# A change to a kernel

A Trainium2 kernel in Tile for eight cores. Each change is traced through the code before it is run; then its result is given, and at the end why.

## The inputs

From the reference program:

~~~python
D_MODEL = 1024
BATCH = 1
SEQ = 2048
DEPTH = 1
ATTN_HEADS = 8
ATTN_KV_HEADS = 2
ATTN_HEAD_DIM = 64
WINDOW = 128
DN_HEADS = 4
DN_KEY_DIM = 128
DN_VALUE_DIM = 128
CONV_WIDTH = 4
CHUNK = 64
D_FF = 4 * D_MODEL
LN_EPS = 1e-5
RMS_EPS = 1e-6
DEEPNORM_ALPHA = (2 * DEPTH) ** 0.25
DEEPNORM_BETA = (8 * DEPTH) ** -0.25
ATTN_Q_W = ATTN_HEADS * ATTN_HEAD_DIM
ATTN_KV_W = ATTN_KV_HEADS * ATTN_HEAD_DIM
DN_QK_W = DN_HEADS * DN_KEY_DIM
DN_V_W = DN_HEADS * DN_VALUE_DIM
DN_CONV_W = 2 * DN_QK_W + DN_V_W
GATE_W = 2 * D_MODEL
SPLIT_POINTS = (
    ATTN_Q_W,
    ATTN_Q_W + ATTN_KV_W,
    ATTN_Q_W + 2 * ATTN_KV_W,
    ATTN_Q_W + 2 * ATTN_KV_W + DN_CONV_W,
    ATTN_Q_W + 2 * ATTN_KV_W + DN_CONV_W + DN_V_W,
    ATTN_Q_W + 2 * ATTN_KV_W + DN_CONV_W + DN_V_W + DN_HEADS,
    ATTN_Q_W + 2 * ATTN_KV_W + DN_CONV_W + DN_V_W + 2 * DN_HEADS,
)
IN_WIDTH = ATTN_Q_W + 2 * ATTN_KV_W + DN_CONV_W + DN_V_W + 2 * DN_HEADS + GATE_W
~~~

The reference program's inputs, by name, type and shape, before any split over the cores:

~~~text
x: bfloat16 [1, 2048, 1024]
w_in: bfloat16 [1, 1024, 4872]
conv_w: bfloat16 [1, 4, 1536]
attn_sinks: bfloat16 [1, 8]
dn_a_log: bfloat16 [1, 4]
dn_dt_bias: bfloat16 [1, 4]
dn_norm_w: bfloat16 [1, 128]
w_attn_out: bfloat16 [1, 512, 1024]
w_dn_out: bfloat16 [1, 512, 1024]
w_out: bfloat16 [1, 1024, 1024]
ln1_g: bfloat16 [1, 1024]
ln1_b: bfloat16 [1, 1024]
w_up: bfloat16 [1, 1024, 4096]
w_down: bfloat16 [1, 4096, 1024]
ln2_g: bfloat16 [1, 1024]
ln2_b: bfloat16 [1, 1024]
~~~

## The kernel

This version passes the check below. Parts that the changes do not touch are left out, as marked.

~~~python
import numpy as np
import ml_dtypes
import concourse.bass as bass
from concourse import mybir
from concourse.kernels.custom_comms.mesh import tile_mesh_allgather_device
from concourse.libnrt import PhysicalAddress, get_dma_mask_from_physical, logical_to_physical_core_id
BF = mybir.dt.bfloat16
F32 = mybir.dt.float32
I32 = mybir.dt.int32
AF = mybir.ActivationFunctionType
ALU = mybir.AluOpType
AX = mybir.AxisListType
ALPHA = 2.0 ** 0.25
GROUPS = [list(range(8))]
LEVELS = [1, 2, 4, 8, 16, 32, 64]
def input_shard_spec():
    return {}
def _consts():
    r = np.arange(128)[:, None]
    c = np.arange(128)[None, :]
    cols = []
    cols.append((r <= c).astype(np.float32))
    cols.append((r > c).astype(np.float32))
    for b in LEVELS:
        same = (r // (2 * b)) == (c // (2 * b))
        cols.append((same & ((r // b) % 2 == 1) & ((c // b) % 2 == 0)).astype(np.float32))
    q = np.arange(128)[:, None]
    kj = np.arange(256)[None, :]
    cols.append(np.where((kj > q) & (kj <= q + 128), 0.0, -1e30))
    return np.ascontiguousarray(np.concatenate(cols, axis=1).astype(ml_dtypes.bfloat16))
def kernel(tc, ins, outs):
    nc = tc.nc
    V, S, T, G = nc.vector, nc.scalar, nc.tensor, nc.gpsimd
# ... lines 34 to 36 left out
    win_d = ins["w_in"][0].rearrange("(k p) n -> p k n", p=128)
# ... lines 38 to 43 left out
    with ExitStack() as es:
        cst = es.enter_context(tc.tile_pool(name="cst", bufs=1))
        wp = es.enter_context(tc.tile_pool(name="wp", bufs=7))
        pp = es.enter_context(tc.tile_pool(name="pp", bufs=2, space=bass.MemoryType.PSUM))
        def ps(shape, dt=F32, tag="c"):
            return pp.tile(shape, dt, name="ps" + tag, tag=tag, bufs=4 if tag == "c" else 2)
        def wload(src, k, n, split=0):
            w = wp.tile([128, 4096], BF, name="wch", tag="w")
            wv = w[:, : k * n].rearrange("p (k n) -> p k n", k=k)
            if split:
                for c in range(split):
                    nn = n // split
                    nc.sync.dma_start(out=wv[:, :, c * nn:(c + 1) * nn], in_=src[:, :, c * nn:(c + 1) * nn])
            else:
                nc.sync.dma_start(out=wv, in_=src)
            return wv
        cpool = es.enter_context(ExitStack())
        xown = cst.tile([128, 2, 1024], BF, name="xown")
        mix = cpool.enter_context(tc.tile_pool(name="mix", bufs=1))
        tmp = cpool.enter_context(tc.tile_pool(name="tmp", bufs=3))
        every = mix.tile([128, 8, 1024], BF, name="every")
        def b2(name, shape=(128, 1024)):
            return tmp.tile(list(shape), BF, name=name, tag="b2", bufs=5)
        def q2(name, shape=(128, 1024)):
            return tmp.tile(list(shape), BF, name=name, tag="q2", bufs=3)
        def p1(name, shape):
            return tmp.tile(list(shape), BF, name=name, tag="p1", bufs=3)
        xh = b2("xh")
        cw = mix.tile([48, 128], BF, name="cw")
        wba = mix.tile([128, 8, 8], BF, name="wba")
        sm = mix.tile([128, 4 + 4 + 8 + 128], BF, name="sm")
        xr = x_d[bass.ds(pid * 256, 256), :].rearrange("(t p) d -> p t d", p=128)
        nc.scalar.dma_start(out=cw[:], in_=ins["conv_w"][0].rearrange("k (t p) -> (k t) p", p=128))
        nc.sync.dma_start(out=xown[:, 0, :], in_=xr[:, 0, :])
        nc.sync.dma_start(out=xown[:, 1, :], in_=xr[:, 1, :])
        nc.sync.dma_start(out=xh[:], in_=x_d[bass.ds(((pid + 7) % 8) * 256 + 128, 128), :])
        nc.sync.dma_start(out=wba[:], in_=win_d[:, :, 2816:2824])
        wk = wload(win_d[:, :, 1280:1792], 8, 512, split=2)
        nc.scalar.dma_start(out=sm[:, 0:4], in_=ins["dn_a_log"][0].partition_broadcast(128))
        nc.scalar.dma_start(out=sm[:, 4:8], in_=ins["dn_dt_bias"][0].partition_broadcast(128))
        cn = _consts()
        ctab = cst.tile([128, cn.shape[1]], BF, name="ctab")
        cd = nc.inline_tensor(cn, name="ctab_const")
        nc.sync.dma_start(out=ctab[:], in_=cd[:, :])
        wv_ = wload(win_d[:, :, 1792:2304], 8, 512)
        wg = [None] * 4
        def load_gate(ci):
            wg[ci] = wload(win_d[:, :, 2824 + ci * 512:2824 + (ci + 1) * 512], 8, 512)
        wq = wload(win_d[:, :, 768:1280], 8, 512)
        nc.sync.dma_start(out=sm[:, 8:16], in_=ins["attn_sinks"][0].partition_broadcast(128))
        nc.sync.dma_start(out=sm[:, 16:144], in_=ins["dn_norm_w"][0].partition_broadcast(128))
        wkv = wload(win_d[:, :, 512:768], 8, 256)
        waq = wp.tile([128, 8, 4, 2, 64], BF, name="waq", tag="w")
        for gg in (0, 1):
            for k in range(8):
                nc.sync.dma_start(out=waq[:, k, :, gg, :], in_=win_d[:, k, gg * 256:(gg + 1) * 256].rearrange("p (j d) -> p j d", j=4))
        load_gate(2)
        load_gate(3)
        wz = wload(win_d[:, :, 2304:2816], 8, 512)
        load_gate(0)
        load_gate(1)
        wao = wload(wao_d, 4, 1024)
        lnw = cst.tile([128, 2, 1024], BF, name="lnw")
        for i, nme in enumerate(("ln1_g", "ln1_b")):
            nc.sync.dma_start(out=lnw[:, i, :], in_=ins[nme][0].partition_broadcast(128))
        wdn = wload(wdn_d, 4, 1024)
        wo = [wload(wo_d[:, :, hf * 512:(hf + 1) * 512], 8, 512) for hf in (0, 1)]
        U = ctab[:, 0:128]
        SL = ctab[:, 128:256]
        LM = [ctab[:, 256 + 128 * i:384 + 128 * i] for i in range(7)]
        bm1 = ctab[:, 256 + 896:256 + 896 + 256]
        ones = cst.tile([128, 128], BF, name="ones")
        V.memset(ones[:], 1.0)
        ident = cst.tile([128, 128], BF, name="ident")
        G.memset(ident[:], 0.0)
        G.affine_select(out=ident[:], in_=ident[:], compare_op=ALU.not_equal, fill=1.0, base=0,
                        pattern=[[-1, 128]], channel_multiplier=1)
        ftab = cst.tile([128, 8], F32, name="ftab")
        V.memset(ftab[:], 1.0)
        V.memset(ftab[:, 0:1], 0.0)
        flag = cst.tile([128, 1], F32, name="flag")
        V.tensor_copy(out=flag[:], in_=ftab[:, bass.ds(pid, 1)])
        p = ps([128, 4, 128], tag="f")
        for i in range(8):
            T.matmul(p[:], lhsT=ones[:], rhs=ones[:].unsqueeze(1).to_broadcast([128, 4, 128]), start=True, stop=True)
        epsT = cst.tile([128, 1], F32, name="epsT")
        V.memset(epsT[:], 1e-5 / ALPHA ** 2)
        warm = cst.tile([128, 1], F32, name="warm")
        ea = mix.tile([128, 4], F32, name="ea")
        S.activation(out=ea[:], in_=sm[:, 0:4], func=AF.Exp)
        S.activation(out=warm[:], in_=ea[:, 0:1], func=AF.Softplus)
        p = ps([128, 48], BF)
        T.transpose(p[:], cw[:], ident[0:48, 0:48])
        cwT = mix.tile([128, 48], F32, name="cwT")
        V.tensor_copy(out=cwT[:], in_=p[:])
        def diag(tile_i, j):
            return every[:, 0:4, :].rearrange("p a b -> p (a b)").rearrange("p (n s) -> p n s", s=128)[:, (tile_i - 4) * 4 + j, :]
        def mk_diag(ti):
            G.tensor_tensor(out=every[:, 0:4, :].rearrange("p a b -> p (a b)").rearrange("p (n s) -> p n s", s=128)[
                :, (ti - 4) * 4:(ti - 4) * 4 + 4, :], in0=ident[:].unsqueeze(1).to_broadcast([128, 4, 128]),
                in1=cwT[:].rearrange("p (j t) -> p j t", j=4)[:, :, ti:ti + 1].to_broadcast([128, 4, 128]), op=ALU.mult)
        for ti in range(4, 12):
            mk_diag(ti)
        xT = mix.tile([128, 8, 384], BF, name="xT")
# ... lines 148 to 156 left out
        V.tensor_scalar(out=xT[:, :, 0:128], in0=p[:], scalar1=flag[:], scalar2=None, op0=ALU.mult)
# ... lines 158 to 162 left out
        sp = mix.tile([128, 8], F32, name="sp")
        V.tensor_tensor(out=sp[:].rearrange("p (h t) -> p t h", t=2), in0=p[:, :, 4:8],
                        in1=sm[:, 4:8].unsqueeze(1).to_broadcast([128, 2, 4]), op=ALU.add)
        S.activation(out=sp[:], in_=sp[:], func=AF.Softplus)
        bt = mix.tile([128, 8], F32, name="bt")
        S.activation(out=bt[:].rearrange("p (h t) -> p t h", t=2), in_=p[:, :, 0:4], func=AF.Tanh, scale=0.5)
        beta = mix.tile([128, 8], F32, name="beta")
        V.tensor_scalar(out=beta[:], in0=bt[:], scalar1=0.5, scalar2=0.5, op0=ALU.mult, op1=ALU.add)
        beta2 = mix.tile([128, 8], F32, name="beta2")
        V.tensor_scalar(out=beta2[:], in0=bt[:], scalar1=0.25, scalar2=0.25, op0=ALU.mult, op1=ALU.add)
        g = mix.tile([128, 8], F32, name="g")
        V.scalar_tensor_tensor(out=g[:].rearrange("p (h t) -> p h t", t=2),
                               in0=sp[:].rearrange("p (h t) -> p h t", t=2), scalar=-1.0,
                               in1=ea[:].unsqueeze(2).to_broadcast([128, 4, 2]), op0=ALU.mult, op1=ALU.mult)
        ghl = mix.tile([128, 2, 8], BF, name="ghl")
        V.tensor_copy(out=ghl[:, 0, :], in_=g[:])
        V.tensor_tensor(out=ghl[:, 1, :], in0=g[:], in1=ghl[:, 0, :], op=ALU.subtract)
        p = ps([128, 24])
        for i, lt in enumerate((U, SL, ones[:])):
            for j in (0, 1):
                T.matmul(p[:, i * 8:(i + 1) * 8], lhsT=lt, rhs=ghl[:, j, :], start=(j == 0), stop=(j == 1))
        ex = mix.tile([128, 24], F32, name="ex")
        S.activation(out=ex[:], in_=p[:], func=AF.Exp)
        def bc(a):
            return a.unsqueeze(2).to_broadcast([128, 8, 128])
        def v4(a):
            return a.rearrange("p (u s) -> p u s", u=4)
        def conv_pe(w, wcol, tile_i, dst, tag, tag2):
# ... lines 191 to 194 left out
            raw = tmp.tile([128, 260], BF, name="raw")
# ... lines 196 to 199 left out
            th = tmp.tile([128, 256], F32, name="th", bufs=2)
            S.activation(out=th[:], in_=p[:], func=AF.Tanh, scale=0.5)
            V.scalar_tensor_tensor(out=dst, in0=th[:], scalar=1.0, in1=p[:], op0=ALU.add, op1=ALU.mult)
        def conv_tile(w, wcol, tile_i, dst):
# ... lines 204 to 207 left out
            raw = tmp.tile([128, 260], BF, name="raw")
            S.copy(out=raw[:, 0:259], in_=p[:])
            acc = tmp.tile([128, 256], F32, name="acc", bufs=2)
# ... lines 211 to 214 left out
            th = tmp.tile([128, 256], F32, name="th", bufs=2)
            S.activation(out=th[:], in_=acc[:], func=AF.Tanh, scale=0.5)
            V.scalar_tensor_tensor(out=dst, in0=th[:], scalar=1.0, in1=acc[:], op0=ALU.add, op1=ALU.mult)
        def rsqrt(dst, x, pool):
            n = x.shape[1]
            i0 = pool.tile([128, n], I32, name="rq_i")
            y = pool.tile([128, n], F32, name="rq_y")
            q = pool.tile([128, n], F32, name="rq_q")
            V.tensor_scalar(out=i0[:], in0=x.bitcast(I32), scalar1=1, scalar2=None, op0=ALU.logical_shift_right)
            V.tensor_scalar(out=y[:].bitcast(I32), in0=i0[:], scalar1=-1.0, scalar2=float(0x5F3759DF),
                            op0=ALU.mult, op1=ALU.add)
            for it in range(2):
                V.tensor_tensor(out=q[:], in0=y[:], in1=y[:], op=ALU.mult)
                V.scalar_tensor_tensor(out=q[:], in0=q[:], scalar=-0.5, in1=x, op0=ALU.mult, op1=ALU.mult)
                V.scalar_tensor_tensor(out=dst if it else y[:], in0=q[:], scalar=1.5, in1=y[:], op0=ALU.add, op1=ALU.mult)
        def ssq_tok(raw, dst, scalar, mul, al, eng, tag="c"):
            sq = al("sq")
            p = ps([128, 8], tag=tag)
            for h in range(4):
                rv = raw[:, h * 256:(h + 1) * 256]
                eng.tensor_tensor(out=sq[:, h * 256:(h + 1) * 256], in0=rv, in1=rv, op=ALU.mult)
            for u in range(7, -1, -1):
                T.matmul(p[:, u:u + 1], lhsT=un(sq, u), rhs=ones[:, 0:1], start=True, stop=True)
            V.tensor_scalar(out=dst, in0=p[:], scalar1=scalar, scalar2=mul, op0=ALU.add, op1=ALU.mult)
        def un(a, u):
            return a[:, u * 128:(u + 1) * 128]
        kT = mix.tile([128, 1024], BF, name="kT")
        for h in range(4):
            conv_pe(wk, h * 128, 4 + h, kT[:, h * 256:(h + 1) * 256], "f", "c")
        gS = tmp.tile([128, 1024], BF, name="gS", tag="g2", bufs=2)
        dm = b2("dm")
        for hf in (0, 1):
            sl = slice(hf * 512, (hf + 1) * 512)
            V.tensor_tensor(out=v4(gS[:, sl]), in0=SL.unsqueeze(1).to_broadcast([128, 4, 128]),
                            in1=ghl[:, 0, hf * 4:hf * 4 + 4].unsqueeze(2).to_broadcast([128, 4, 128]), op=ALU.mult)
            p = ps([128, 512], tag="a")
            T.matmul(p[:], lhsT=U, rhs=gS[:, sl], start=True, stop=True)
            S.activation(out=dm[:, sl], in_=p[:], func=AF.Exp)
        kss = mix.tile([128, 8], F32, name="kss")
        ssq_tok(kT, kss[:], 4e-6, 1.0, b2, V)
        br2 = mix.tile([128, 8], F32, name="br2")
        V.reciprocal(out=br2[:], in_=kss[:])
        V.tensor_tensor(out=br2[:], in0=br2[:], in1=beta[:], op=ALU.mult)
        beg = mix.tile([128, 8], F32, name="beg")
        V.tensor_tensor(out=beg[:], in0=br2[:], in1=ex[:, 0:8], op=ALU.mult)
        A = b2("A")
        for hf in (0, 1):
            sl = slice(hf * 512, (hf + 1) * 512)
            p = ps([128, 512])
            for i in range(4):
                u = hf * 4 + i
                T.matmul(un(p, i), lhsT=un(kT, u), rhs=un(kT, u), start=True, stop=True)
            for i in range(4):
                u = hf * 4 + i
                V.scalar_tensor_tensor(out=un(A, u), in0=un(p, i), scalar=br2[:, u:u + 1], in1=un(dm, u),
                                       op0=ALU.mult, op1=ALU.mult)
        R = mix.tile([128, 8, 2, 128], BF, name="R")
        kdec = mix.tile([128, 1024], BF, name="kdec")
        ktv = b2("ktv")
        p = ps([128, 8, 128], BF, tag="a")
        for u in range(8):
            T.transpose(p[:, u, :], un(kT, u), ident[:])
        S.copy(out=ktv[:].rearrange("p (u s) -> p u s", u=8), in_=p[:])
        idb = ident[:].unsqueeze(1).to_broadcast([128, 4, 128])
        def t1(name):
            return tmp.tile([128, 512], BF, name=name, tag="t1", bufs=10)
        TT = {}
        Tm, Tt = [None, None], [None, None]
        HF = (0, 1)
        for li, b in enumerate(LEVELS):
            am, W, P_, nTt, nTm = [0, 0], [0, 0], [0, 0], [0, 0], [None, None]
            for hf in HF:
                am[hf] = tmp.tile([128, 512], BF, name="am", tag="am", bufs=6)
                eng = V if li < 2 else G
                eng.tensor_tensor(out=v4(am[hf][:]), in0=v4(A[:, hf * 512:(hf + 1) * 512]),
                                  in1=LM[li].unsqueeze(1).to_broadcast([128, 4, 128]), op=ALU.mult)
            if li == 0:
                for hf in HF:
                    p = ps([128, 512], BF)
                    for i in range(4):
                        T.transpose(un(p, i), un(am[hf], i), ident[:])
                    nTt[hf] = t1("Tt")
                    V.tensor_tensor(out=v4(nTt[hf][:]), in0=idb, in1=v4(p[:]), op=ALU.subtract)
                    nTm[hf] = t1("Tm")
                    V.tensor_tensor(out=v4(nTm[hf][:]), in0=idb, in1=v4(am[hf][:]), op=ALU.subtract)
            else:
                for hf in HF:
                    p = ps([128, 512])
                    for i in range(4):
                        T.matmul(un(p, i), lhsT=un(am[hf], i), rhs=un(Tt[hf], i), start=True, stop=True)
                    W[hf] = t1("W")
                    V.tensor_tensor(out=v4(W[hf][:]), in0=idb, in1=v4(p[:]), op=ALU.subtract)
                for hf in HF:
                    p = ps([128, 512])
                    for i in range(4):
                        T.matmul(un(p, i), lhsT=un(Tm[hf], i), rhs=un(W[hf], i), start=True, stop=True)
                    nTt[hf] = t1("Tt")
                    S.copy(out=nTt[hf][:], in_=p[:])
                    if li < 6:
                        p = ps([128, 512])
                        for i in range(4):
                            T.matmul(un(p, i), lhsT=un(W[hf], i), rhs=un(Tm[hf], i), start=True, stop=True)
                        nTm[hf] = t1("Tm")
                        (S.copy if hf else V.tensor_copy)(out=nTm[hf][:], in_=p[:])
            Tm, Tt = nTm, nTt
        TT = {0: Tt[0], 1: Tt[1]}
        br = mix.tile([128, 8], F32, name="br")
        rsqrt(br[:], kss[:], mix)
        V.tensor_tensor(out=br[:], in0=br[:], in1=beta2[:], op=ALU.mult)
        vT = b2("vT")
        for h in range(4):
            conv_pe(wv_, h * 128, 8 + h, vT[:, h * 256:(h + 1) * 256], "a", "a")
        def Ttu(u):
            return un(TT[u // 4], u % 4)
        G.tensor_tensor(out=R[:, :, 1, :], in0=ktv[:].rearrange("p (u s) -> p u s", u=8), in1=bc(beg[:]), op=ALU.mult)
        G.tensor_tensor(out=kdec[:].rearrange("p (u s) -> p u s", u=8), in0=ktv[:].rearrange("p (u s) -> p u s", u=8),
                        in1=bc(ex[:, 8:16]), op=ALU.mult)
        for hf in (0, 1):
            p = ps([128, 4, 128], BF, tag="a")
            for i in range(4):
                T.transpose(p[:, i, :], un(vT, hf * 4 + i), ident[:])
            V.tensor_tensor(out=R[:, hf * 4:hf * 4 + 4, 0, :], in0=p[:],
                            in1=br[:, hf * 4:hf * 4 + 4].unsqueeze(2).to_broadcast([128, 4, 128]), op=ALU.mult)
        EI = b2("EI")
        G.tensor_tensor(out=EI[:].rearrange("p (u s) -> p u s", u=8), in0=ident[:].unsqueeze(1).to_broadcast([128, 8, 128]),
                        in1=bc(ex[:, 16:24]), op=ALU.mult)
        uw = mix.tile([128, 8, 256], BF, name="uw")
        for up in range(4):
            p = ps([128, 2, 256])
            for i in (0, 1):
                u = up * 2 + i
                T.matmul(p[:, i, :], lhsT=Ttu(u), rhs=R[:, u].rearrange("p a b -> p (a b)"), start=True, stop=True)
            V.tensor_scalar(out=uw[:, up * 2:up * 2 + 2, 128:256], in0=p[:, :, 128:256], scalar1=-1.0, scalar2=None, op0=ALU.mult)
            S.copy(out=uw[:, up * 2:up * 2 + 2, 0:128], in_=p[:, :, 0:128])
        MT = mix.tile([128, 1024], BF, name="MT")
        MB0 = mix.tile([128, 4, 256], BF, name="MB0")
        for hf in (0, 1):
            p = ps([128, 512])
            for i in range(4):
                u = hf * 4 + i
                T.matmul(un(p, i), lhsT=uw[:, u, 128:256], rhs=un(kdec, u), start=True, stop=False)
                T.matmul(un(p, i), lhsT=ident[:], rhs=un(EI, u), start=False, stop=True)
            sl = slice(hf * 512, (hf + 1) * 512)
            V.tensor_copy(out=MT[:, sl], in_=p[:])
            p = ps([128, 2, 256])
            for i in (0, 1):
                u = (hf * 2 + i) * 2
                T.matmul(p[:, i, :], lhsT=un(kdec, u), rhs=uw[:, u, :], start=True, stop=False)
                T.matmul(p[:, i, 128:256], lhsT=ident[:], rhs=un(EI, u), start=False, stop=True)
            S.copy(out=MB0[:, hf * 2:hf * 2 + 2, :], in_=p[:])
        pay = mix.tile([128, 1024], BF, name="pay")
        for hp in (0, 1):
            p = ps([128, 2, 2, 128])
            for i in (0, 1):
                h = hp * 2 + i
                u = h * 2 + 1
                T.matmul(p[:, i, 0, :], lhsT=MB0[:, h, 128:256], rhs=un(MT, u), start=True, stop=True)
                T.matmul(p[:, i, 1, :], lhsT=un(MT, u), rhs=MB0[:, h, 0:128], start=True, stop=False)
                T.matmul(p[:, i, 1, :], lhsT=un(kdec, u), rhs=uw[:, u, 0:128], start=False, stop=True)
            (S.copy if hp else V.tensor_copy)(out=pay[:, hp * 512:(hp + 1) * 512], in_=p[:].rearrange("p a b c -> p (a b c)"))
        tile_mesh_allgather_device(tc, every[:], pay[:], "R p f -> S p R f", replica_groups=GROUPS, stream="st")
        tg = mix.tile([128, 16, 256], BF, name="tg")
        ma = tg[:, 0:8, :]
        def gate_chunk(ci):
            w = wg[ci]
            for pr in (0, 1):
                p = ps([128, 2, 256], tag="f")
                for i in (0, 1):
                    c = (pr * 2 + i) * 128
                    for k in range(8):
                        T.matmul(p[:, i, :], lhsT=w[:, k, c:c + 128], rhs=xT[:, k, 128:384], start=(k == 0), stop=(k == 7))
                S.activation(out=tg[:, ci * 4 + pr * 2:ci * 4 + pr * 2 + 2, :], in_=p[:], func=AF.Tanh, scale=0.5)
        nwT = mix.tile([128, 1024], BF, name="nwT")
        for hf in (0, 1):
            p = ps([128, 512])
            for i in range(4):
                u = hf * 4 + i
                T.matmul(un(p, i), lhsT=R[:, u, 1, :], rhs=Ttu(u), start=True, stop=True)
            S.activation(out=nwT[:, hf * 512:(hf + 1) * 512], in_=p[:], func=AF.Copy, scale=-1.0)
        qT = q2("qT")
        for h in range(4):
            conv_tile(wq, h * 128, h, qT[:, h * 256:(h + 1) * 256])
        eqo = mix.tile([128, 8], F32, name="eqo")
        ssq_tok(qT, eqo[:], 4e-6, 128 * 128e-6, q2, G)
        dmT = q2("dmT")
        for hf in (0, 1):
            p = ps([128, 512])
            for i in range(4):
                u = hf * 4 + i
                T.matmul(un(p, i), lhsT=un(gS, u), rhs=U, start=True, stop=True)
            S.activation(out=dmT[:, hf * 512:(hf + 1) * 512], in_=p[:], func=AF.Exp)
        G.affine_select(out=dmT[:].rearrange("p (u s) -> p u s", u=8), in_=dmT[:].rearrange("p (u s) -> p u s", u=8),
                        compare_op=ALU.is_ge, fill=0.0, base=0, pattern=[[0, 8], [1, 128]], channel_multiplier=-1)
        aT = mix.tile([128, 1024], BF, name="aT")
        for hf in (0, 1):
            sl = slice(hf * 512, (hf + 1) * 512)
            p = ps([128, 512])
            for i in (3, 2, 1, 0):
                u = hf * 4 + i
                T.matmul(un(p, i), lhsT=un(kT, u), rhs=un(qT, u), start=True, stop=True)
            V.tensor_tensor(out=aT[:, sl], in0=p[:], in1=dmT[:, sl], op=ALU.mult)
        gb = tmp.tile([128, 1024], BF, name="gb", tag="g2", bufs=2)
        G.tensor_copy(out=gb[:].rearrange("p (u s) -> p u s", u=8), in_=bc(ghl[:, 0, :]))
        eGb = q2("eGb")
        qgT = mix.tile([128, 1024], BF, name="qgT")
        for hf in (0, 1):
            sl = slice(hf * 512, (hf + 1) * 512)
            p = ps([128, 512])
            for i in range(4):
                u = hf * 4 + i
                T.matmul(un(p, i), lhsT=un(gb, u), rhs=U, start=True, stop=True)
            S.activation(out=eGb[:, sl], in_=p[:], func=AF.Exp)
            V.tensor_tensor(out=qgT[:, sl], in0=qT[:, sl], in1=eGb[:, sl], op=ALU.mult)
        aqT = mix.tile([128, 4, 256], BF, name="aqT")
        for j in range(4):
            p = ps([128, 256], tag="a")
            for k in range(8):
                lt = waq[:, k, j].rearrange("p g d -> p (g d)")
                T.matmul(p[:], lhsT=lt, rhs=xT[:, k, 128:384], start=(k == 0), stop=(k == 7))
            S.copy(out=aqT[:, j, :], in_=p[:])
        akT = mix.tile([128, 384], BF, name="akT")
        p = ps([128, 384], tag="a")
        for k in range(8):
            T.matmul(p[:], lhsT=wkv[:, k, 0:128], rhs=xT[:, k, :], start=(k == 0), stop=(k == 7))
        S.copy(out=akT[:], in_=p[:])
        av = mix.tile([128, 3, 128], BF, name="av")
        p = ps([128, 3, 128], tag="a")
        for t in range(3):
            for k in range(8):
                T.matmul(p[:, t, :], lhsT=xT[:, k, t * 128:(t + 1) * 128], rhs=wkv[:, k, 128:256],
                         start=(k == 0), stop=(k == 7))
        S.copy(out=av[:], in_=p[:])
        bm0 = mix.tile([128, 256], BF, name="bm0")
        nbig = mix.tile([128, 1], F32, name="nbig")
        G.tensor_scalar(out=nbig[:], in0=flag[:], scalar1=1e30, scalar2=-1e30, op0=ALU.mult, op1=ALU.add)
        G.tensor_copy(out=bm0[:], in_=bm1)
        G.tensor_scalar(out=bm0[:, 0:128], in0=bm1[:, 0:128], scalar1=nbig[:], scalar2=None, op0=ALU.min)
        sink = mix.tile([128, 8], F32, name="sink")
        G.tensor_copy(out=sink[:], in_=sm[:, 8:16])
        oaT = mix.tile([128, 4, 256], BF, name="oaT")
        for t in (0, 1):
            bmk = bm0[:] if t == 0 else bm1
            oa = tmp.tile([128, 512], BF, name="oa", bufs=2)
            for gg in (0, 1):
                hs = slice(gg * 4, gg * 4 + 4)
                mx = tmp.tile([128, 4], F32, name="mx", bufs=2)
                sb = []
                for pr in (0, 1):
                    p = ps([128, 2, 256], tag="a")
                    T.matmul(p[:], lhsT=ident[:], rhs=bmk.unsqueeze(1).to_broadcast([128, 2, 256]), start=True, stop=False)
                    for i in (0, 1):
                        T.matmul(p[:, i, :], lhsT=aqT[gg * 64:(gg + 1) * 64, pr * 2 + i, t * 128:(t + 1) * 128],
                                 rhs=akT[gg * 64:(gg + 1) * 64, t * 128:t * 128 + 256], start=False, stop=(i == 1))
                    V.reduce_max(out=mx[:, pr * 2:pr * 2 + 2], in_=p[:], axis=AX.X)
                    sb.append(p)
                nm = tmp.tile([128, 4], F32, name="nm", bufs=2)
                V.scalar_tensor_tensor(out=nm[:], in0=mx[:], scalar=0.125, in1=sink[:, hs], op0=ALU.mult, op1=ALU.max)
                V.tensor_scalar(out=nm[:], in0=nm[:], scalar1=-1.0, scalar2=None, op0=ALU.mult)
                rs = tmp.tile([128, 4], F32, name="rs", bufs=2)
                P = tmp.tile([128, 4, 256], BF, name="P", bufs=2)
                for i in range(4):
                    S.activation(out=P[:, i, :], in_=sb[i // 2][:, i % 2, :], func=AF.Exp, scale=0.125,
                                 bias=nm[:, i:i + 1], accum_out=rs[:, i:i + 1])
                esk = tmp.tile([128, 4], F32, name="esk", bufs=2)
                G.tensor_tensor(out=esk[:], in0=sink[:, hs], in1=nm[:], op=ALU.add)
                S.activation(out=esk[:], in_=esk[:], func=AF.Exp)
                G.tensor_tensor(out=rs[:], in0=rs[:], in1=esk[:], op=ALU.add)
                G.tensor_scalar(out=rs[:], in0=rs[:], scalar1=2.0 * ALPHA, scalar2=None, op0=ALU.mult)
                V.reciprocal(out=rs[:], in_=rs[:])
                p = ps([128, 2, 4, 128], BF, tag="a")
                for kt in (0, 1):
                    for i in range(4):
                        T.transpose(p[:, kt, i, :], P[:, i, kt * 128:(kt + 1) * 128], ident[:])
                pT = tmp.tile([128, 2, 4, 128], BF, name="pT", bufs=2)
                V.tensor_copy(out=pT[:], in_=p[:])
                p = ps([128, 4, 64], tag="a")
                for i in range(4):
                    for kt in (0, 1):
                        T.matmul(p[:, i, :], lhsT=pT[:, kt, i, :], rhs=av[:, t + kt, gg * 64:(gg + 1) * 64],
                                 start=(kt == 0), stop=(kt == 1))
                V.tensor_tensor(out=oa[:, gg * 256:(gg + 1) * 256].rearrange("p (h d) -> p h d", h=4), in0=p[:],
                                in1=rs[:].unsqueeze(2).to_broadcast([128, 4, 64]), op=ALU.mult)
            p = ps([128, 4, 128], BF, tag="a")
            for i in range(4):
                T.transpose(p[:, i, :], oa[:, i * 128:(i + 1) * 128], ident[:])
            S.copy(out=oaT[:, :, t * 128:(t + 1) * 128], in_=p[:])
        gate_chunk(2)
        gate_chunk(3)
        zsw = mix.tile([128, 2, 512], BF, name="zsw")
        nwb = mix.tile([128, 128], F32, name="nwb")
        G.tensor_scalar(out=nwb[:], in0=sm[:, 16:144], scalar1=0.5 * 128.0 ** 0.5, scalar2=None, op0=ALU.mult)
        for t in (0, 1):
            p = ps([128, 512], tag="f")
            for k in range(8):
                T.matmul(p[:], lhsT=xT[:, k, 128 + t * 128:256 + t * 128], rhs=wz[:, k, :], start=(k == 0), stop=(k == 7))
            zt = tmp.tile([128, 512], F32, name="zt", tag="zt", bufs=1)
            S.activation(out=zt[:], in_=p[:], func=AF.Tanh, scale=0.5)
            V.scalar_tensor_tensor(out=zt[:], in0=zt[:], scalar=1.0, in1=p[:], op0=ALU.add, op1=ALU.mult)
            G.tensor_tensor(out=zsw[:, t].rearrange("p (h d) -> p h d", h=4), in0=zt[:].rearrange("p (h d) -> p h d", h=4),
                            in1=nwb[:].unsqueeze(1).to_broadcast([128, 4, 128]), op=ALU.mult)
        gate_chunk(0)
        gate_chunk(1)
        for t in (0, 1):
            tk = slice(t * 128, (t + 1) * 128)
            for hf in (0, 1):
                p = ps([128, 4, 128], tag="a")
# ... lines 521 to 525 left out
                V.scalar_tensor_tensor(out=ma[:, hf * 4:hf * 4 + 4, tk], in0=tg[:, hf * 4:hf * 4 + 4, tk], scalar=1.0,
                                       in1=p[:], op0=ALU.add, op1=ALU.mult)
        post = tc.high_priority()
        post.__enter__()
        def ev(j, h0, n, w):
            return every[:, j].rearrange("p (h w d) -> p h w d", h=4, w=2)[:, h0:h0 + n, w, :]
        for j in range(1, 7):
            for hp in (0, 1):
                p = ps([128, 2, 128])
                T.matmul(p[:], lhsT=ident[:], rhs=ev(j, hp * 2, 2, 1), start=True, stop=False)
                for i in (0, 1):
                    h = hp * 2 + i
                    T.matmul(p[:, i, :], lhsT=ev(j, h, 1, 0)[:, 0, :], rhs=ev(j - 1, h, 1, 1)[:, 0, :],
                             start=False, stop=(i == 1))
                (S.copy if hp else V.tensor_copy)(out=ev(j, hp * 2, 2, 1), in_=p[:])
        S0 = mix.tile([128, 4, 128], BF, name="S0")
        V.tensor_scalar(out=S0[:], in0=every[:, bass.ds((pid + 7) % 8, 1), :].rearrange(
            "p a (h w d) -> p (a h) w d", h=4, w=2)[:, :, 1, :], scalar1=flag[:], scalar2=None, op0=ALU.mult)
        S1 = mix.tile([128, 4, 128], BF, name="S1")
        p = ps([128, 4, 128])
        for h in range(4):
            T.matmul(p[:, h, :], lhsT=un(MT, h * 2), rhs=S0[:, h, :], start=True, stop=False)
            T.matmul(p[:, h, :], lhsT=ident[:], rhs=MB0[:, h, 0:128], start=False, stop=True)
        S.copy(out=S1[:], in_=p[:])
        ogT = mix.tile([128, 4, 256], BF, name="ogT")
        x1 = cst.tile([128, 2, 1024], BF, name="x1")
        x1T = cst.tile([128, 8, 256], BF, name="x1T")
        mT = mix.tile([128, 8, 256], BF, name="mT")
        def layer_norm(zp, fin, gb_, dst, lp):
            n = len(zp)
            st = lp.tile([128, 3, 6], F32, name="bst", bufs=2)
            for i, (a, lo, hi) in enumerate(zp):
                V.bn_stats(out=st[:, i, :], in_=a)
            mv = lp.tile([128, 2], F32, name="mv", bufs=2)
            V.bn_aggr(out=mv[:], in_=st[:, 0:n, :].rearrange("p a b -> p (a b)"))
            rstd = lp.tile([128, 1], F32, name="rstd", bufs=2)
            S.activation(out=rstd[:], in_=mv[:, 1:2], func=AF.Sqrt, bias=epsT[:])
            V.reciprocal(out=rstd[:], in_=rstd[:])
            nmr = lp.tile([128, 1], F32, name="nmr", bufs=2)
            V.scalar_tensor_tensor(out=nmr[:], in0=mv[:, 0:1], scalar=-1.0, in1=rstd[:], op0=ALU.mult, op1=ALU.mult)
            for a, lo, hi, eng in fin:
                xn = lp.tile([128, 512], BF, name="xn", bufs=2)
                xv = xn[:, 0:hi - lo]
                if eng == "S":
                    S.activation(out=xv, in_=a, func=AF.Identity, scale=rstd[:], bias=nmr[:])
                else:
                    V.tensor_scalar(out=xv, in0=a, scalar1=mv[:, 0:1], scalar2=rstd[:], op0=ALU.subtract, op1=ALU.mult)
                V.tensor_tensor(out=xv, in0=xv, in1=gb_[:, 0, lo:hi], op=ALU.mult)
                V.tensor_tensor(out=dst[:, lo:hi], in0=xv, in1=gb_[:, 1, lo:hi], op=ALU.add)
        def o_stage(t, Sx):
            vn = p1("vn", (128, 4, 128))
            p = ps([128, 4, 128])
            for h in range(4):
                u = h * 2 + t
                T.matmul(p[:, h, :], lhsT=un(nwT, u), rhs=Sx[:, h, :], start=True, stop=False)
                T.matmul(p[:, h, :], lhsT=Ttu(u), rhs=R[:, u, 0, :], start=False, stop=True)
            V.tensor_copy(out=vn[:], in_=p[:])
            p = ps([128, 4, 128])
            for h in range(4):
                u = h * 2 + t
                T.matmul(p[:, h, :], lhsT=un(qgT, u), rhs=Sx[:, h, :], start=True, stop=False)
                T.matmul(p[:, h, :], lhsT=un(aT, u), rhs=vn[:, h, :], start=False, stop=True)
            return p
        def rms_stage(ops):
            ssq = tmp.tile([128, 8], F32, name="ssq", bufs=1)
            junk = tmp.tile([128, 128], BF, name="junk", bufs=1)
# ... lines 592 to 595 left out
            rso = tmp.tile([128, 8], F32, name="rso", bufs=1)
            rsqrt(rso[:], ssq[:], tmp)
            for t in (0, 1):
# ... lines 599 to 606 left out
                S.activation(out=ogT[:, :, t * 128:(t + 1) * 128], in_=p[:], func=AF.Copy, scale=0.5 / ALPHA)
        def merge_stage(t):
            tk = slice(t * 128, (t + 1) * 128)
            for hf in (0, 1):
# ... lines 611 to 619 left out
                V.tensor_tensor(out=mT[:, hf * 4:hf * 4 + 4, tk], in0=mb[:], in1=ma[:, hf * 4:hf * 4 + 4, tk], op=ALU.add)
        def ln_stage(t):
            tk = slice(t * 128, (t + 1) * 128)
            zp = []
# ... lines 624 to 639 left out
        S.activation(out=warm[:], in_=mT[:, 0, 0:1], func=AF.Sqrt, scale=0.0, bias=epsT[:])
# ... lines 641 to 645 left out
        ff = es.enter_context(tc.tile_pool(name="ff", bufs=1, reuse_waits="tile"))
        ftmp = es.enter_context(tc.tile_pool(name="ftmp", bufs=2, reuse_waits="tile"))
        hT = ff.tile([128, 32, 256], BF, name="hT")
        RA = ALPHA ** -0.5
# ... lines 650 to 652 left out
        lnw2 = ff.tile([128, 2, 1024], BF, name="lnw2")
# ... lines 654 to 656 left out
        for c in range(8):
            w = ff.tile([128, 4, 1024], BF, name="wd%d" % c)
            nc.sync.dma_start(out=w[:], in_=wdown_d[:, c * 4:(c + 1) * 4, :])
            wd.append(w)
        def relu2(p, dst):
            r = ftmp.tile([128, 512], BF, name="r")
            rv = r[:].rearrange("p (a b) -> p a b", a=dst.shape[1])
            S.activation(out=rv, in_=p[:], func=AF.Relu, scale=RA)
            V.tensor_tensor(out=dst, in0=rv, in1=rv, op=ALU.mult)
        SPL = 3
# ... lines 667 to 683 left out
        outb = ff.tile([128, 2, 1024], BF, name="outb")
        def send(t, pieces):
            evs = [ff.tile([128, 8, hi - lo], BF, name="ev%d_%d" % (t, lo)) for lo, hi in pieces]
            for ev, (lo, hi) in zip(evs, pieces):
                with tc.collective(replica_groups=GROUPS, shared_outs=[ev[:]], sems=1, stream=("o", t, lo),
                                   alternate_barrier_sems=True) as cc:
                    for arm in tc.SwitchCoreId([mybir.EngineType.Pool], n=256):
# ... lines 691 to 699 left out
                        if r == 0:
                            cc.wait_inc(cc.sems[0], total, acquire=[ev[:]])
                nc.sync.dma_start(out=out[0].rearrange("(r t p) d -> t p r d", t=2, p=128)[t][:, :, lo:hi], in_=ev[:],
                                  cond=(pid == 0))
        for t in (0, 1):
            zp = []
            for lo, hi in ((0, 512), (512, 768), (768, 1024)):
# ... lines 707 to 714 left out
                if dv:
                    z = ftmp.tile([128, 512], F32, name="z", bufs=3)
# ... lines 717 to 724 left out
~~~

## The check

Each version is built for the chip and then run in the instruction-level simulator with its race detector on. The run must end, and the outputs must be finite and agree with the reference within bounds. A version can fail by a data race, a semaphore race, a deadlock, NaN or inf, wrong values, a read of memory that it has not written, or a refusal by the build. The simulator fills memory that was never written with NaN and refuses most reads of bytes that still belong to an earlier tile. Tile gives a tile its slot at its first write; tiles of one tag take their slots in the order in which the code first writes them, while other ready work may be reordered; a deadlock over slots is found when the kernel is built.

## Change 1, to the kernel above

~~~diff
--- before.py
+++ after.py
@@ -77,15 +77,16 @@
         nc.sync.dma_start(out=xown[:, 0, :], in_=xr[:, 0, :])
         nc.sync.dma_start(out=xown[:, 1, :], in_=xr[:, 1, :])
         nc.sync.dma_start(out=xh[:], in_=x_d[bass.ds(((pid + 7) % 8) * 256 + 128, 128), :])
+        wk = wload(win_d[:, :, 1280:1792], 8, 512, split=2)
         nc.sync.dma_start(out=wba[:], in_=win_d[:, :, 2816:2824])
-        wk = wload(win_d[:, :, 1280:1792], 8, 512, split=2)
         nc.scalar.dma_start(out=sm[:, 0:4], in_=ins["dn_a_log"][0].partition_broadcast(128))
         nc.scalar.dma_start(out=sm[:, 4:8], in_=ins["dn_dt_bias"][0].partition_broadcast(128))
         cn = _consts()
         ctab = cst.tile([128, cn.shape[1]], BF, name="ctab")
         cd = nc.inline_tensor(cn, name="ctab_const")
-        nc.sync.dma_start(out=ctab[:], in_=cd[:, :])
+        nc.sync.dma_start(out=ctab[:, 0:256], in_=cd[:, 0:256])
         wv_ = wload(win_d[:, :, 1792:2304], 8, 512)
+        nc.sync.dma_start(out=ctab[:, 256:], in_=cd[:, 256:])
         wg = [None] * 4
         def load_gate(ci):
             wg[ci] = wload(win_d[:, :, 2824 + ci * 512:2824 + (ci + 1) * 512], 8, 512)
@@ -93,10 +94,7 @@
         nc.sync.dma_start(out=sm[:, 8:16], in_=ins["attn_sinks"][0].partition_broadcast(128))
         nc.sync.dma_start(out=sm[:, 16:144], in_=ins["dn_norm_w"][0].partition_broadcast(128))
         wkv = wload(win_d[:, :, 512:768], 8, 256)
-        waq = wp.tile([128, 8, 4, 2, 64], BF, name="waq", tag="w")
-        for gg in (0, 1):
-            for k in range(8):
-                nc.sync.dma_start(out=waq[:, k, :, gg, :], in_=win_d[:, k, gg * 256:(gg + 1) * 256].rearrange("p (j d) -> p j d", j=4))
+        waq = wload(win_d[:, :, 0:512], 8, 512)
         load_gate(2)
         load_gate(3)
         wz = wload(win_d[:, :, 2304:2816], 8, 512)
@@ -258,6 +256,12 @@
         beg = mix.tile([128, 8], F32, name="beg")
         V.tensor_tensor(out=beg[:], in0=br2[:], in1=ex[:, 0:8], op=ALU.mult)
         A = b2("A")
+        AMT = {}
+        def mk_am(li, hf):
+            AMT[li, hf] = tmp.tile([128, 512], BF, name="am", tag="am", bufs=6)
+            eng = V if li < 2 else G
+            eng.tensor_tensor(out=v4(AMT[li, hf][:]), in0=v4(A[:, hf * 512:(hf + 1) * 512]),
+                              in1=LM[li].unsqueeze(1).to_broadcast([128, 4, 128]), op=ALU.mult)
         for hf in (0, 1):
             sl = slice(hf * 512, (hf + 1) * 512)
             p = ps([128, 512])
@@ -268,6 +272,7 @@
                 u = hf * 4 + i
                 V.scalar_tensor_tensor(out=un(A, u), in0=un(p, i), scalar=br2[:, u:u + 1], in1=un(dm, u),
                                        op0=ALU.mult, op1=ALU.mult)
+            mk_am(0, hf)
         R = mix.tile([128, 8, 2, 128], BF, name="R")
         kdec = mix.tile([128, 1024], BF, name="kdec")
         ktv = b2("ktv")
@@ -284,10 +289,9 @@
         for li, b in enumerate(LEVELS):
             am, W, P_, nTt, nTm = [0, 0], [0, 0], [0, 0], [0, 0], [None, None]
             for hf in HF:
-                am[hf] = tmp.tile([128, 512], BF, name="am", tag="am", bufs=6)
-                eng = V if li < 2 else G
-                eng.tensor_tensor(out=v4(am[hf][:]), in0=v4(A[:, hf * 512:(hf + 1) * 512]),
-                                  in1=LM[li].unsqueeze(1).to_broadcast([128, 4, 128]), op=ALU.mult)
+                if li:
+                    mk_am(li, hf)
+                am[hf] = AMT[li, hf]
             if li == 0:
                 for hf in HF:
                     p = ps([128, 512], BF)
@@ -352,16 +356,16 @@
             p = ps([128, 512])
             for i in range(4):
                 u = hf * 4 + i
-                T.matmul(un(p, i), lhsT=uw[:, u, 128:256], rhs=un(kdec, u), start=True, stop=False)
-                T.matmul(un(p, i), lhsT=ident[:], rhs=un(EI, u), start=False, stop=True)
+                T.matmul(un(p, i), lhsT=uw[:, u, 128:256], rhs=un(kdec, u), start=True, stop=True)
             sl = slice(hf * 512, (hf + 1) * 512)
-            V.tensor_copy(out=MT[:, sl], in_=p[:])
+            V.tensor_tensor(out=MT[:, sl], in0=p[:], in1=EI[:, sl], op=ALU.add)
             p = ps([128, 2, 256])
             for i in (0, 1):
                 u = (hf * 2 + i) * 2
-                T.matmul(p[:, i, :], lhsT=un(kdec, u), rhs=uw[:, u, :], start=True, stop=False)
-                T.matmul(p[:, i, 128:256], lhsT=ident[:], rhs=un(EI, u), start=False, stop=True)
-            S.copy(out=MB0[:, hf * 2:hf * 2 + 2, :], in_=p[:])
+                T.matmul(p[:, i, :], lhsT=un(kdec, u), rhs=uw[:, u, :], start=True, stop=True)
+            S.copy(out=MB0[:, hf * 2:hf * 2 + 2, 0:128], in_=p[:, :, 0:128])
+            V.tensor_tensor(out=MB0[:, hf * 2:hf * 2 + 2, 128:256], in0=p[:, :, 128:256],
+                            in1=EI[:].rearrange("p (h t s) -> p h t s", t=2, s=128)[:, hf * 2:hf * 2 + 2, 0, :], op=ALU.add)
         pay = mix.tile([128, 1024], BF, name="pay")
         for hp in (0, 1):
             p = ps([128, 2, 2, 128])
@@ -429,14 +433,16 @@
         for j in range(4):
             p = ps([128, 256], tag="a")
             for k in range(8):
-                lt = waq[:, k, j].rearrange("p g d -> p (g d)")
-                T.matmul(p[:], lhsT=lt, rhs=xT[:, k, 128:384], start=(k == 0), stop=(k == 7))
+                T.matmul(p[:], lhsT=waq[:, k, j * 128:(j + 1) * 128], rhs=xT[:, k, 128:384], start=(k == 0), stop=(k == 7))
             S.copy(out=aqT[:, j, :], in_=p[:])
         akT = mix.tile([128, 384], BF, name="akT")
         p = ps([128, 384], tag="a")
         for k in range(8):
             T.matmul(p[:], lhsT=wkv[:, k, 0:128], rhs=xT[:, k, :], start=(k == 0), stop=(k == 7))
         S.copy(out=akT[:], in_=p[:])
+        akS = tmp.tile([128, 512], BF, name="am", tag="am", bufs=6)
+        for half in (0, 1):
+            nc.gpsimd.dma_start(out=akS[half * 64:half * 64 + 64, 0:384], in_=akT[64 - half * 64:128 - half * 64, :])
         av = mix.tile([128, 3, 128], BF, name="av")
         p = ps([128, 3, 128], tag="a")
         for t in range(3):
@@ -463,8 +469,9 @@
                     p = ps([128, 2, 256], tag="a")
                     T.matmul(p[:], lhsT=ident[:], rhs=bmk.unsqueeze(1).to_broadcast([128, 2, 256]), start=True, stop=False)
                     for i in (0, 1):
-                        T.matmul(p[:, i, :], lhsT=aqT[gg * 64:(gg + 1) * 64, pr * 2 + i, t * 128:(t + 1) * 128],
-                                 rhs=akT[gg * 64:(gg + 1) * 64, t * 128:t * 128 + 256], start=False, stop=(i == 1))
+                        rows = slice(i * 64, i * 64 + 64)
+                        T.matmul(p[:, i, :], lhsT=aqT[rows, gg * 2 + pr, t * 128:(t + 1) * 128],
+                                 rhs=(akT if i == gg else akS)[rows, t * 128:t * 128 + 256], start=False, stop=(i == 1))
                     V.reduce_max(out=mx[:, pr * 2:pr * 2 + 2], in_=p[:], axis=AX.X)
                     sb.append(p)
                 nm = tmp.tile([128, 4], F32, name="nm", bufs=2)
@@ -532,21 +539,19 @@
         for j in range(1, 7):
             for hp in (0, 1):
                 p = ps([128, 2, 128])
-                T.matmul(p[:], lhsT=ident[:], rhs=ev(j, hp * 2, 2, 1), start=True, stop=False)
                 for i in (0, 1):
                     h = hp * 2 + i
                     T.matmul(p[:, i, :], lhsT=ev(j, h, 1, 0)[:, 0, :], rhs=ev(j - 1, h, 1, 1)[:, 0, :],
-                             start=False, stop=(i == 1))
-                (S.copy if hp else V.tensor_copy)(out=ev(j, hp * 2, 2, 1), in_=p[:])
+                             start=True, stop=True)
+                V.tensor_tensor(out=ev(j, hp * 2, 2, 1), in0=p[:], in1=ev(j, hp * 2, 2, 1), op=ALU.add)
         S0 = mix.tile([128, 4, 128], BF, name="S0")
         V.tensor_scalar(out=S0[:], in0=every[:, bass.ds((pid + 7) % 8, 1), :].rearrange(
             "p a (h w d) -> p (a h) w d", h=4, w=2)[:, :, 1, :], scalar1=flag[:], scalar2=None, op0=ALU.mult)
         S1 = mix.tile([128, 4, 128], BF, name="S1")
         p = ps([128, 4, 128])
         for h in range(4):
-            T.matmul(p[:, h, :], lhsT=un(MT, h * 2), rhs=S0[:, h, :], start=True, stop=False)
-            T.matmul(p[:, h, :], lhsT=ident[:], rhs=MB0[:, h, 0:128], start=False, stop=True)
-        S.copy(out=S1[:], in_=p[:])
+            T.matmul(p[:, h, :], lhsT=un(MT, h * 2), rhs=S0[:, h, :], start=True, stop=True)
+        V.tensor_tensor(out=S1[:], in0=p[:], in1=MB0[:, :, 0:128], op=ALU.add)
         ogT = mix.tile([128, 4, 256], BF, name="ogT")
         x1 = cst.tile([128, 2, 1024], BF, name="x1")
         x1T = cst.tile([128, 8, 256], BF, name="x1T")
~~~

### Trace

1. The diff, in order.
 - The `wk` load moves ahead of the `wba` DMA (tag `w`, sync queue).
 - The `ctab` load splits at column 256.
 - `waq` becomes a plain `wload` of `[128, 8, 512]`, still tag `w`.
 - `mk_am` creates the `am` tiles; level 0 is now made inside the `A` loop.
 - `MT` and `MB0` get `EI` by a Vector add instead of an identity matmul.
 - `aqT` takes contiguous 128-column slices of `waq`.
 - `akS` is new, tag `am`, filled by two `nc.gpsimd.dma_start` copies from `akT`.
 - The score matmuls use `rows = slice(i * 64, i * 64 + 64)`.
 - The `ev` recurrence and `S1` drop identity matmuls for Vector adds.

2. Weight slots. The order of first writes in tag `w` stays `wk, wv_, wq, wkv, waq`, gate 2, gate 3: seven slots for `bufs=7`. `wz` is eighth and takes the slot of `wk`, whose last reader is `conv_pe` for keys. The move of `wba` alters no tag order, so no new slot cycle arises.

3. Does any reader of `ctab` run ahead of its part? `U` and `SL` lie in 0:256. `LM` starts at 256 and `bm1` at 1152, ending at 1408, the full width 11·128. The second DMA covers `256:`. The readers all follow both DMAs in the code, so Tile gives each one a wait on the writer of its columns. Every byte has a writer.

4. The `am` tiles. `mk_am(0, 0)` reads `A[:, 0:512]` after its four `scalar_tensor_tensor` writes u = 0..3; `mk_am(0, 1)` follows u = 4..7. Levels 1 to 6 run `if li: mk_am(li, hf)`. That is 14 tiles in the former order, and level 0 finds `AMT[0, hf]` already present. `LM`, `v4` and `G` exist before the calls.

5. `akS` is the fifteenth `am` tile, with six slots. Its predecessors' readers are the T-inverse matmuls and transposes, all earlier in the code and none dependent on `akS`. The DMAs write columns 0:384 of both partition halves: half 0 gives `akS[0:64] = akT[64:128]`, half 1 gives `akS[64:128] = akT[0:64]`. Reads go to `t * 128 + 256`, at most 384, so columns 384:512 stay unread. No SBUF is added.

6. Do the heads still match? Old `aqT[gg*64.., j]` held head gg·4 + j. New `waq[:, k, j*128:(j+1)*128]` holds heads 2j (rows 0-63) and 2j+1 (rows 64-127). With gg = 1, pr = 0, i = 1: tile `gg*2+pr` = 2, rows 64-127, head 5 = 4 + 0·2 + 1. Keys: i == gg, so `akT[64:128]`, group 1. With gg = 1, i = 0: head 4, keys `akS[0:64] = akT[64:128]`, group 1. With gg = 0, i = 1: `akS[64:128] = akT[0:64]`, group 0. `sb[i // 2][:, i % 2, :]` keeps the same head order. The values are right, and `lhsT` and `rhs` start on the same partition.

7. `EI` adds. `V.tensor_tensor(out=MT[:, sl], in0=p[:], in1=EI[:, sl]...)` has one PSUM input and one SBUF input, which is legal. For `MB0`, u = 2h, and `(h t s)` at t = 0 selects block 2h; shapes are `[128, 2, 128]` on both sides. `S.copy` and the Vector add read one bank from two engines; Tile serialises a same-bank pair of two engines. With `start=True` on both matmuls of the bank, the second clears only bits, and nothing accumulates afterwards, so the first result stands.

8. The `ev` loop, j = 1, 3 and 6: `p` gets two `start=True, stop=True` products in disjoint columns, then `ev(j, ..., 1)` is read and written in place with one access pattern. `ev(j - 1, h, 1, 1)` was written in the trip before, and j = 1 reads the gathered block 0. Both halves are now Vector instructions, with Tile's waits between them and the matmuls. `S1` adds `MB0[:, :, 0:128]`, shape `[128, 4, 128]`, to match `p`. These close.

9. Now the PSUM side of the score matmuls. `p = ps([128, 2, 256], tag="a")` in fp32 is 2·256·4 = 2048 bytes, exactly one bank. The identity matmul with K = 128 writes all of it with `start=True`. Then i = 0 has K = 64 from partition 0, and i = 1 has K = 64 from partition 64. In the old code both started at `gg*64`: for a given bank, one row tile only. In the new code the two consecutive matmuls sit at row positions 0 and 64.

10. Are these two writes ordered? The first writes `p[:, 0, :]`, bytes 0-1023 of the bank, and the second writes bytes 1024-2047, on all 128 partitions, hence all four quadrants. The Trainium skill's TensorE page says that matmuls on distinct row groups run concurrently, starting about 4 ns apart. Queue order therefore does not separate the two streams of 256 columns.

11. Could disjoint columns save it? The skill's PSUM page says that different row tiles may not access the same bank at the same time, that the ISA cannot restrict this, and that two such writes into one bank × quadrant raise the collision error from four fp32 columns per matmul up. Here there are 256 each. Disjoint columns do not help, since the conflict is by bank.

12. Could Tile insert a wait? Both are TensorE instructions; Tile leaves such a pair to queue order, which suffices except across row tiles. It asks that each row tile have its own PSUM tile, and here `p` is one tile for both. The identity matmul occupies all rows before the pair, so it orders itself ahead of each, but nothing like it stands between i = 0 and i = 1.

13. How often is the pattern met? t = 0, gg = 0, pr = 0 already has i = 0 on `akT[0:64]` and i = 1 on `akS[64:128]`. The middle trip t = 0, gg = 1, pr = 1 pairs `akS[0:64]` with `akT[64:128]`, and t = 1, gg = 1, pr = 1 likewise. All eight pairs have it, whatever the scheduling of other work, unless something happens to separate them. i = 1 of gg = 0 waits on the `akS` DMA, which may delay the first pair; for gg = 1 it is i = 0 that reads `akS`, so later pairs are ready together.

14. Remaining places. The bodies of `conv_pe`, `ln_stage`, `merge_stage`, `rms_stage` and `send` are partly left out, and the diff does not alter them. The other partition-sliced matmuls in the diff keep K = 128.

15. Weighing. Indexing, slot order, accumulation bits and operand rules all come out sound. The single fault found is the pair of row-tile writes into one PSUM bank with no wait between them, present in every score tile. The forecast is a data race of the PSUM bank kind; the residual doubt is whether the detector reports TensorE against TensorE.

Verdict before the run: it fails with a data race (chance of passing: 27 in 100).

### Result

The version failed with a data race.

~~~text
concourse.bass_interp.WorkerRaceCondition: Worker process crashed during simulation: 1 (exit code 1), 2 (exit code 1), 3 (exit code 1), 4 (exit code 1), 5 (exit code 1), 6 (exit code 1), 7 (exit code 1), 8 (exit code 1)
Worker 1 raised bass_rust.PsumBankConflict: PSUM bank conflict (core 0): PE WRITE(psa_1168) and the earlier PE WRITE(psa_1168) both use PSUM bank 7, partitions 0-31, and nothing orders them: the earlier instruction is PE instruction #1298 and engine PE is only synchronized with PE instructions through #1244. PSUM collision: two Tensor Engine matmuls from different row tiles (stationary operands at SBUF partitions 0 and 64, tiling mode 64x128) write the same PSUM bank quadrant (partitions 0-127 and 0-127) without ordering. The PE array runs different row tiles of one tiling mode concurrently; o [cut]
Prior Instruction I-1170 :  PE Matmult wait:S[DMASW0_88]>=16 out=[dt.float32@psa_1168_set:[[512, 128], [1, 256]]] in=[dt.bfloat16@am_1081_set:[[512, 64], [1, 256]], dt.bfloat16@aqT_1029_set+512:[[1024, 64], [1, 128]]] start_tensor_calc=False stop_tensor_calc=False tile_size=(64, 128) tile_position=(0, 0) ldweights=False  layer=timed_kernel
Current Instruction I-1171 :  PE Matmult out=[dt.float32@psa_1168_set+256:[[512, 128], [1, 256]]] in=[dt.bfloat16@akT_1070_set+24576:[[384, 64], [1, 256]], dt.bfloat16@aqT_1029_set+66048:[[1024, 64], [1, 128]]] start_tensor_calc=False stop_tensor_calc=True tile_size=(64, 128) tile_position=(64, 0) ldweights=False  update:S[PE_88]+=3 layer=timed_kernel
Prior Instruction Traceback:
File "kernel.py", line 473, in kernel
T.matmul(p[:, i, :], lhsT=aqT[rows, gg * 2 + pr, t * 128:(t + 1) * 128],
~~~

## Trying a fix

Steps 9 to 13 found it. The pair at psa_1168, I-1170 (`aqT` offset 512, `akS`, position 0) and I-1171 (position 64), is gg = 1, pr = 0, t = 0: unordered writes to bank 7. The message is cut after "concurrently". Here each of the two row tiles gets its own bank.

~~~diff
--- before.py
+++ after.py
@@ -466,12 +466,12 @@
                 mx = tmp.tile([128, 4], F32, name="mx", bufs=2)
                 sb = []
-                for pr in (0, 1):
+                for i in (0, 1):
+                    rows = slice(i * 64, i * 64 + 64)
                     p = ps([128, 2, 256], tag="a")
                     T.matmul(p[:], lhsT=ident[:], rhs=bmk.unsqueeze(1).to_broadcast([128, 2, 256]), start=True, stop=False)
-                    for i in (0, 1):
-                        rows = slice(i * 64, i * 64 + 64)
-                        T.matmul(p[:, i, :], lhsT=aqT[rows, gg * 2 + pr, t * 128:(t + 1) * 128],
-                                 rhs=(akT if i == gg else akS)[rows, t * 128:t * 128 + 256], start=False, stop=(i == 1))
-                    V.reduce_max(out=mx[:, pr * 2:pr * 2 + 2], in_=p[:], axis=AX.X)
+                    for pr in (0, 1):
+                        T.matmul(p[:, pr, :], lhsT=aqT[rows, gg * 2 + pr, t * 128:(t + 1) * 128],
+                                 rhs=(akT if i == gg else akS)[rows, t * 128:t * 128 + 256], start=False, stop=(pr == 1))
+                    V.reduce_max(out=mx[:].rearrange("p (a b) -> p b a", b=2)[:, i, :], in_=p[:], axis=AX.X)
                     sb.append(p)
                 nm = tmp.tile([128, 4], F32, name="nm", bufs=2)
@@ -481,5 +481,5 @@
                 P = tmp.tile([128, 4, 256], BF, name="P", bufs=2)
                 for i in range(4):
-                    S.activation(out=P[:, i, :], in_=sb[i // 2][:, i % 2, :], func=AF.Exp, scale=0.125,
+                    S.activation(out=P[:, i, :], in_=sb[i % 2][:, i // 2, :], func=AF.Exp, scale=0.125,
                                  bias=nm[:, i:i + 1], accum_out=rs[:, i:i + 1])
                 esk = tmp.tile([128, 4], F32, name="esk", bufs=2)
~~~

Each score bank now takes both 64-row products from one row position; the two positions use separate banks. Local head h sits in `sb[h % 2][:, h // 2, :]`, and `mx` is written at columns i and i + 2, so `nm`, `P` and `oa` keep their order. Tag `a` still has two score tiles per trip. The main risks are the stepped `mx` output and a later fault, in the Vector adds or `akS`, that the stopped run did not reach. Chance of passing: 85 in 100.

The patched version passed the check.

The pass confirms one bank per row position and the regrouped heads, in the simulator; the patched version was not run on a chip. It cures the fault. It gives up the direct succession of row positions 0 and 64: the second tile's identity matmul, on all 128 rows, now stands between their products. The new `mx` columns and `sb[i % 2]` ran only together. No other printed bank mixes row positions.

## Why change 1 failed

The deciding rule comes from the Trainium skill's PSUM page: different row tiles of one tiling mode run concurrently and may not write one bank quadrant unordered, whichever columns they write. Before the change both products of a bank used `gg*64`, one row tile, so queue order sufficed.

A run on the chip would be harmed: the page measured error 1004 at four or more fp32 columns per matmul; each matmul here writes 256.

The trace in hindsight. The forecast was right. Steps 9 to 12 decided it, and they hold.

Recounted: the 2048-byte bank, the eight pairs, the head map, the fourteen earlier `am` tiles and the 1408 columns of `ctab` hold. Step 5's list of the readers of those tiles is incomplete: the level-0 tiles are also read by the Vector subtract that makes `nTm[hf]`. That read too is earlier in the code and does not depend on `akS`, so the step's conclusion stands.

The result settles the doubt of step 15, since the detector does report TensorE against TensorE. It shows one pair, the first of gg = 1 at t = 0; tag `a` has two slots, filled in code order, so both gg = 0 pairs of t = 0 had already run by then. Why neither was reported is not shown, and the message says nothing of the later pairs of step 13. Step 12's view that the identity matmul is ordered before the pair rested on inference; the patched version keeps that matmul in front of the products of each bank and passed the check.

To carry over, when a change moves matmul operands to other start partitions with K below 128, list the row tile of each matmul writing a PSUM bank: two different row tiles of one tiling mode in one bank quadrant need ordering or separate PSUM tiles, even for disjoint columns.
